# A change to a kernel

A Trainium2 kernel in Tile. Each change is traced through the code before it is run; then its result is given, and at the end why.

## The inputs

From the reference program:

~~~python
D_MODEL = 1024
BATCH = 1
SEQ = 512
DEPTH = 2
GRID_W = 64
CTX_LEN = 256
Q_BLOCK = 128
ROPE_BASE = 10000.0
EPS = 1e-6
A_HEADS = 4
A_HD = 64
A_VD = 2 * A_HD
B_HEADS = 8
B_NOPE = 64
B_ROPE = 32
B_QK = B_NOPE + B_ROPE
B_VD = 64
B_QLORA = 384
B_KVLORA = 256
POOL_WINDOWS = (2, 4, 8, 16)
POOL_GROUP = 128
C_WIDTH = len(POOL_WINDOWS) * POOL_GROUP
D_WIDTH = 512
N_BRANCH = 4
BRANCH_W = 512
D_FF = 4 * D_MODEL
IN_SIZES = (2 * A_HEADS * A_HD, 2 * A_HEADS * A_HD, A_HEADS * A_VD,
            B_QLORA, B_KVLORA, B_ROPE,
            C_WIDTH,
            D_WIDTH, D_WIDTH, D_WIDTH,
            N_BRANCH * D_MODEL)
D_IN = sum(IN_SIZES)
kernel_name = 'hybrid_parallel_gated_diffusion_block'
_drawn_inputs = setup_inputs
def setup_inputs(seed: int = 0) -> dict:
    key = jax.random.key(seed)
    ks = jax.random.split(key, 26)
    f32 = jnp.float32
    def nrm(k, shape, scale):
        return jax.random.normal(k, shape, f32) * scale
    def gain(k, shape, noise=0.05):
        return 1.0 + nrm(k, shape, noise)
    return {
        'x': nrm(ks[0], (BATCH, SEQ, D_MODEL), 1.0),
        'c': nrm(ks[1], (BATCH, D_MODEL), 1.0),
        'ctx': nrm(ks[2], (BATCH, CTX_LEN, D_MODEL), 1.0),
        'c_ctx': nrm(ks[3], (D_MODEL,), 1.0),
        'w_mod': nrm(ks[4], (DEPTH, D_MODEL, 6 * D_MODEL), D_MODEL ** -0.5),
        'b_mod': nrm(ks[5], (DEPTH, 6 * D_MODEL), 0.02),
        'g_norm1': gain(ks[6], (DEPTH, D_MODEL)),
        'g_norm2': gain(ks[7], (DEPTH, D_MODEL)),
        'w_in': nrm(ks[8], (DEPTH, D_MODEL, D_IN), D_MODEL ** -0.5),
        'gq_a': gain(ks[9], (DEPTH, A_HD)),
        'gk_a': gain(ks[10], (DEPTH, A_HD)),
        'lam_a': nrm(ks[11], (DEPTH, 4, A_HD), 0.1),
        'g_sub_a': gain(ks[12], (DEPTH, A_VD)),
        'g_cq': gain(ks[13], (DEPTH, B_QLORA)),
        'w_uq': nrm(ks[14], (DEPTH, B_QLORA, B_HEADS * B_QK), B_QLORA ** -0.5),
        'g_ckv': gain(ks[15], (DEPTH, B_KVLORA)),
        'w_ukv': nrm(ks[16], (DEPTH, B_KVLORA, B_HEADS * (B_NOPE + B_VD)), B_KVLORA ** -0.5),
        'gq_b': gain(ks[17], (DEPTH, B_QK)),
        'gk_b': gain(ks[18], (DEPTH, B_QK)),
        'w_pool': nrm(ks[19], (DEPTH, len(POOL_WINDOWS), POOL_GROUP, POOL_GROUP), POOL_GROUP ** -0.5),
        's_pool': gain(ks[20], (DEPTH, C_WIDTH), 0.1),
        'w_conv': nrm(ks[21], (DEPTH, 3, D_WIDTH), 3 ** -0.5),
        'w_branch': nrm(ks[22], (DEPTH, N_BRANCH, BRANCH_W, D_MODEL), BRANCH_W ** -0.5),
        'w_o': nrm(ks[23], (DEPTH, D_MODEL, D_MODEL), D_MODEL ** -0.5),
        'w_ff1': nrm(ks[24], (DEPTH, D_MODEL, D_FF), D_MODEL ** -0.5),
        'w_ff2': nrm(ks[25], (DEPTH, D_FF, D_MODEL), D_FF ** -0.5),
    }
def setup_inputs(seed=0):
    import zlib
    import numpy as np
    out = dict(_drawn_inputs(seed))
    spreads = {}
    factors = {'gq_a': 8.0,
     'gk_a': 8.0,
     'lam_a': 3.855,
     'g_sub_a': 4.611,
     'g_cq': 8.0,
     'g_ckv': 8.0,
     'gq_b': 8.0,
     'gk_b': 8.0}
    for name, (base, spread) in spreads.items():
        noise = np.random.default_rng([zlib.crc32(name.encode()), seed]).standard_normal(out[name].shape)
        drawn = base * np.exp(spread * noise) if base else spread * noise
        out[name] = jnp.asarray(drawn.astype(out[name].dtype))
    for name, factor in factors.items():
        out[name] = (out[name] * factor).astype(out[name].dtype)
    return out
~~~

## The kernel

This version passes the check below. Parts that the changes do not touch are left out, as marked.

~~~python
import math
from contextlib import ExitStack
import concourse.bass as bass
import concourse.tile as tile
from concourse import mybir
from concourse.masks import make_identity
from concourse._compat import with_exitstack
F32 = mybir.dt.float32
F32R = mybir.dt.float32r
I32 = mybir.dt.int32
AF = mybir.ActivationFunctionType
ALU = mybir.AluOpType
AX = mybir.AxisListType
DEPTH = 2
CT = 256
T = 768
# ... lines 17 to 29 stand in the diff
    hpool = pool("h", 16)
    gpool = pool("g", 24)
    xpool = pool("x", 8)
    wrp = pool("wr", 2)
    wpl = pool("w", 6)
# ... lines 35 to 41 stand in the diff
    psp = pool("psp", 1, space=bass.MemoryType.PSUM)
    ptp = pool("ptp", 2, space=bass.MemoryType.PSUM)
    uid = [0]
    def nm(s):
        uid[0] += 1
        return f"{s}_{uid[0]}"
    def g_tile(shape=(128, T), n="g"):
        return gpool.tile(list(shape), F32R, tag="g", name=nm(n))
    def tmp(shape=(128, 800), n="tmp"):
        return tpool.tile(list(shape), F32, tag="tmp", name=nm(n))
# ... lines 52 to 65 stand in the diff
        else:
            hi = wpl.tile([128, n], F32R, tag="w", name=nm("wh"))
            lo = wpl.tile([128, n], F32R, tag="w", name=nm("wl"))
        S.activation(hi, raw, AF.Copy)
        V.tensor_tensor(out=lo, in0=raw, in1=hi, op=ALU.subtract)
        return hi, lo
    def split_to(hi, lo, src):
# ... lines 73 to 79 stand in the diff
        V.tensor_scalar(y.bitcast(I32), v.bitcast(I32), -0.5, 1597463007.0, op0=ALU.mult, op1=ALU.add)
        for _ in range(3):
            V.tensor_tensor(out=t, in0=y, in1=y, op=ALU.mult)
            V.scalar_tensor_tensor(out=h, in0=t, scalar=-0.5, in1=v, op0=ALU.mult, op1=ALU.mult)
            V.scalar_tensor_tensor(out=y, in0=h, scalar=1.5, in1=y, op0=ALU.add, op1=ALU.mult)
        return y
# ... lines 86 to 107 stand in the diff
        V.tensor_scalar(thv, thv, 0.5, 0.5, op0=ALU.mult, op1=ALU.add)
        V.tensor_tensor(out=silu, in0=silu, in1=thv, op=ALU.mult)
    def mod_bias(l, ch, nv):
        m = mods[l][:, 8 * ch:8 * ch + 8, 0:nv]
        V.tensor_tensor(out=m, in0=m, in1=col(l, C_BM + 8 * ch, 8).unsqueeze(2).to_broadcast([128, 8, nv]), op=ALU.add)
# ... lines 113 to 124 stand in the diff
            PE.transpose(pt[:, 2 * j:2 * j + 2], row[0:2, j * 128:(j + 1) * 128], ident[0:2, 0:2])
        V.tensor_tensor(out=mods[l][:, 8 * ch:8 * ch + 8, :], in0=pt.rearrange("p (a b) -> p a b", b=2),
                        in1=col(l, C_BM + 8 * ch, 8).unsqueeze(2).to_broadcast([128, 8, 2]), op=ALU.add)
    def mod_chunk(l, ch):
        nv = 2 if l < DEPTH - 1 or ch < 2 else 1
# ... lines 130 to 142 stand in the diff
                for j in range(4):
                    PE.transpose(pt[:, j * 128:(j + 1) * 128], acc[v][:, (4 * h + j) * 128:(4 * h + j + 1) * 128], ident)
# ... lines 145 to 153 stand in the diff
            for i, (w, a) in enumerate(((wh, ah), (wh, al), (wl, ah))):
                for c0, c1, _ in segs(full):
                    PE.matmul(ps[:, CT + c0:CT + c1], lhsT=w[:, kt, col0:col0 + 128], rhs=a[:, c0:c1],
                              start=(kt == 0 and i == 0), stop=(kt == n - 1 and i == 2))
    def acc_square(x_t, ss, first, full):
        c0 = 0 if full else CT
# ... lines 160 to 165 left out
    def modnorm(l, x_t, ss, c_g, m0, full):
        t0 = 0 if full else 2
# ... lines 168 to 181 left out
        V.tensor_tensor(out=dg[:, t0:6, :], in0=ident.unsqueeze(1).to_broadcast([128, n, 128]),
                        in1=r.unsqueeze(2).to_broadcast([128, n, 128]), op=ALU.mult)
        R = mm()
        for c0, c1, _ in segs(full):
            PE.matmul(R[:, CT + c0:CT + c1], lhsT=ones, rhs=dg[:, c0 // 128:c1 // 128, :].rearrange("p a b -> p (a b)"),
                      start=True, stop=True)
        res = []
        for d in range(8):
# ... lines 190 to 195 left out
            for c0, c1, v in segs(full):
                sh = mods[l][:, 8 * m0 + d, v:v + 1]
                S.activation(hi[:, c0:c1], t[:, c0:c1], AF.Identity, bias=sh)
                V.scalar_tensor_tensor(out=lo[:, c0:c1], in0=t[:, c0:c1], scalar=sh, in1=hi[:, c0:c1].bitcast(F32),
                                       op0=ALU.add, op1=ALU.subtract)
            res.append((hi, lo))
# ... lines 202 to 212 stand in the diff
            def bc(o, n):
                return rw[:, r0 + o:r0 + o + n].unsqueeze(1).to_broadcast([128, 6, n])
            V.tensor_tensor(out=TA[:, 2 * i], in0=ra[:, 0], in1=bc(0, 64), op=ALU.mult)
            V.tensor_tensor(out=TA[:, 2 * i + 1, :, 0:32], in0=ra[:, 1, :, 0:32], in1=bc(32, 32), op=ALU.mult)
            V.tensor_tensor(out=TA[:, 2 * i + 1, :, 32:64], in0=ra[:, 1, :, 32:64], in1=bc(0, 32), op=ALU.mult)
        for i, r0 in enumerate((R_GQB + 64, R_GKB + 64)):
            def bc(o, n):
                return rw[:, r0 + o:r0 + o + n].unsqueeze(1).to_broadcast([128, 6, n])
            V.tensor_tensor(out=TB[:, 2 * i], in0=rb[:, 0], in1=bc(0, 32), op=ALU.mult)
            V.tensor_tensor(out=TB[:, 2 * i + 1, :, 0:16], in0=rb[:, 1, :, 0:16], in1=bc(16, 16), op=ALU.mult)
            V.tensor_tensor(out=TB[:, 2 * i + 1, :, 16:32], in0=rb[:, 1, :, 16:32], in1=bc(0, 16), op=ALU.mult)
        V.tensor_tensor(out=gno, in0=rw[:, R_GQB:R_GQB + 64], in1=rw[:, R_GKB:R_GKB + 64], op=ALU.mult)
        sm = st()
        for i in range(2):
            a = R_LAM + 128 * i
            V.tensor_tensor(out=rw[:, a:a + 64], in0=rw[:, a:a + 64], in1=rw[:, a + 64:a + 128], op=ALU.mult)
            V.tensor_reduce(sm[:, i:i + 1], rw[:, a:a + 64], axis=AX.X, op=ALU.add)
        S.activation(sm[:, 2:4], sm[:, 0:2], AF.Exp)
        li = 0.8 - 0.6 * math.exp(-0.3 * l)
        V.tensor_scalar(neglam, sm[:, 3:4], sm[:, 2:3], -li, op0=ALU.subtract, op1=ALU.add)
    def tokmm(ps, off, n, h, w, tt, passes_w):
        nk = len(h)
        sl = slice(tt * 128, tt * 128 + 128)
        for kt in range(nk):
# ... lines 237 to 251 left out
        res = [(g_tile(n="qkh"), g_tile(n="qkl")) for _ in range(2)]
# ... lines 253 to 285 left out
    def a_v(l, h1, hp):
        w = chunk_w(l, 4 + hp)
        res = [[None, None], [None, None]]
        for hf, tl in enumerate(halves(False)):
# ... lines 290 to 292 left out
            for hd in range(2):
                v = g_tile((128, 3, 2, 128), "va")
                src = ps[:, :768].rearrange("p (n c) -> p n c", c=256)[:, :, hd * 128:(hd + 1) * 128]
# ... lines 296 to 298 left out
    def scores(qh, ql, kh, kl, pr, t, nk):
        ps = psp.tile([128, 1024], F32, tag="s", name=nm("sc"))
# ... lines 301 to 309 stand in the diff
        S.activation(e[:, :nk], ps[:, :nk], AF.Exp, bias=s_[:, i:i + 1], accum_out=s_[:, i + 2:i + 3])
        return e
    def a_attn(l, q, k, v, head, ydr):
        t0 = 2 if l == DEPTH - 1 else 0
        ob = xt_tile(F32, (128, 6, 128), "ob")
        ms = st(16)
        r1 = st(16)
        for t in range(t0, 6):
            nk = CT if t < 2 else T
# ... lines 319 to 325 stand in the diff
            V.tensor_scalar(s_[:, 5:6], s_[:, 2:3], s_[:, 4:5], neglam, op0=ALU.mult, op1=ALU.mult)
            V.scalar_tensor_tensor(out=es[0][:, :nk], in0=es[1][:, :nk], scalar=s_[:, 5:6], in1=es[0][:, :nk],
# ... lines 328 to 331 left out
            for b0 in range(0, nt, 3):
                bn = min(3, nt - b0)
                pt = pst(bn * 128)
# ... lines 335 to 338 left out
            po = pst(256)
            for kt in range(nt):
                rhs = v[kt // 3][:, kt % 3].rearrange("p a b -> p (a b)")
                PE.matmul(po, lhsT=ph[:, kt, :], rhs=rhs, start=(kt == 0), stop=False)
# ... lines 343 to 350 stand in the diff
        r = rsqrt(ms[:, t0:6], n, 1.0 / 128)
# ... lines 352 to 365 stand in the diff
            return x[:, t0:t0 + n, a:b].unsqueeze(2).to_broadcast([128, n, g, b - a])
        V.tensor_tensor(out=rbuf[:, :, :, 0:16], in0=u[:, :, :, 16:32], in1=tb(GS, 0, 16), op=ALU.mult)
        V.tensor_tensor(out=rbuf[:, :, :, 16:32], in0=u[:, :, :, 0:16], in1=tb(GS, 16, 32), op=ALU.mult)
        V.tensor_tensor(out=u, in0=u, in1=tb(GC, 0, 32), op=ALU.mult)
        V.tensor_tensor(out=dst, in0=u, in1=rbuf, op=ALU.add)
# ... lines 371 to 377 left out
        cq = [(g_tile(n="cqh"), g_tile(n="cql")) for _ in range(3)]
# ... lines 379 to 403 left out
        ckv = [(g_tile(n="ckvh"), g_tile(n="ckvl")) for _ in range(2)]
# ... lines 405 to 429 left out
    def b_q(l, cq, g):
# ... lines 431 to 436 left out
        res = [(g_tile(n="bqh"), g_tile(n="bql")) for _ in range(4)]
        for p in range(1 if last else 0, 3):
# ... lines 439 to 451 left out
            def rb(a, n):
# ... lines 453 to 456 left out
            rope_b_apply(qn[:, :, :, 64:96], rr[:, 0], 2, 4, 0, 2 * p, rr[:, 1])
            for h2 in range(2):
# ... lines 459 to 470 stand in the diff
            return hi[:, kt * 256:(kt + 1) * 256], lo[:, kt * 256:(kt + 1) * 256]
        res = [(g_tile(n="bkh"), g_tile(n="bkl")) for _ in range(2)]
        vt = [g_tile((128, 6, 2, 64), "bv") for _ in range(2)]
        for hf, tl in enumerate(halves(False)):
            ps = mm()
            for j, tt in enumerate(tl):
                tokmm(ps, j * 256, 256, ckv, w, tt, None)
            p3 = ps[:, :768].rearrange("p (a f) -> p a f", f=128)
            sq = tmp((128, 6, 64))
            S.activation(sq, p3[:, :, 0:64], AF.Square)
            ss = st(16)
            V.tensor_reduce(ss[:, 0:6], sq, axis=AX.X, op=ALU.add)
            r = rsqrt(ss, 6, 1.0 / 64)
            kn = tmp((128, 6, 96))
            V.tensor_tensor(out=kn[:, :, 0:64], in0=p3[:, :, 0:64], in1=r.unsqueeze(2).to_broadcast([128, 6, 64]), op=ALU.mult)
            V.tensor_tensor(out=kn[:, :, 0:64], in0=kn[:, :, 0:64], in1=gno.unsqueeze(1).to_broadcast([128, 6, 64]), op=ALU.mult)
            S.activation(kn[:, :, 64:96].rearrange("p (n h) f -> p n h f", h=2),
                         krope[:, 3 * hf:3 * hf + 3, :].unsqueeze(2).to_broadcast([128, 3, 2, 32]), AF.Copy)
            for hd in range(2):
                v4 = p3.rearrange("p (n h) f -> p n h f", h=2)[:, :, hd, 64:128]
                vv = vt[hd][:, 3 * hf:3 * hf + 3]
                split_to(vv[:, :, 0, :], vv[:, :, 1, :], v4)
            for hd in range(2):
                pt = pst(384)
                for j in range(3):
                    PE.transpose(pt[:96, j * 128:(j + 1) * 128], kn[:, 2 * j + hd, :], ident)
                split_to(res[hd][0][:96, hf * 384:(hf + 1) * 384], res[hd][1][:96, hf * 384:(hf + 1) * 384], pt[:96, :])
# ... lines 498 to 504 stand in the diff
            nt = nk // 128
            nb = (nt + 2) // 3
            ph = [xt_tile(F32R, (128, 3, 256), "ph") for _ in range(nb)]
# ... lines 508 to 514 stand in the diff
                for b in range(nb):
                    bn = min(3, nt - 3 * b)
                    pt = pst(bn * 128)
# ... lines 518 to 521 left out
            po = pst(256)
            for kt in range(nt):
                for i, b in enumerate((ph, pl)):
                    PE.matmul(po, lhsT=v[:, kt].rearrange("p a b -> p (a b)"), rhs=b[kt // 3][:, kt % 3, :],
# ... lines 526 to 533 stand in the diff
    def pad_segs(full, a, b):
        return ([(0, CT, a)] if full else []) + [(CT, T, b)]
    def pool_branch(l, h1, g, ydr):
        full = l < DEPTH - 1
        wh, wl = dunit(l, g)
        ps = mm()
        dense(ps, wh, wl, 0, h1, full)
# ... lines 541 to 551 stand in the diff
        while w < 2 ** (g + 1):
# ... lines 553 to 564 left out
            ers = (784 - sh,)
# ... lines 566 to 573 stand in the diff
            split_to(dh[:, c0:c1], dl[:, c0:c1], sv)
        ps2 = mm()
        hi, lo = wload(wpool[l, :, g * 128:(g + 1) * 128], 128)
        dense(ps2, hi.unsqueeze(1), lo.unsqueeze(1), 0, [(dh, dl)], full)
# ... lines 578 to 584 stand in the diff
        wh, wl = dunit(l, 12 + i)
        ps = mm()
# ... lines 587 to 589 left out
        wh, wl = dunit(l, 8 + i)
        ps = mm()
# ... lines 592 to 600 stand in the diff
        y = tmp()
# ... lines 602 to 604 left out
        V.scalar_tensor_tensor(out=y[:, lo_:769], in0=u[:, lo_ + 1:770], scalar=wc(1), in1=y[:, lo_:769], op0=ALU.mult, op1=ALU.add)
        V.scalar_tensor_tensor(out=y[:, lo_:769], in0=u[:, lo_ + 2:771], scalar=wc(2), in1=y[:, lo_:769], op0=ALU.mult, op1=ALU.add)
        wh, wl = dunit(l, 4 + i)
        ps = mm()
# ... lines 609 to 615 stand in the diff
        wh, wl = dunit(l, 16 + 8 * n + d)
        ps = mm()
        dense(ps, wh, wl, 0, h1, full)
        gt = pdp.tile([128, T], F32, tag="pd", name=nm("gt"))
# ... lines 620 to 638 stand in the diff
        c0 = 0 if full else CT
# ... lines 640 to 652 stand in the diff
        early = [(n, d) for n in order for d in range(8)][:NG[l]]
        fill = [lambda i=i: conv_branch(l, h1, i, ydr) for i in range(4)]
        fill += [lambda g=g: pool_branch(l, h1, g, ydr) for g in range(4)]
        fill += [lambda n=n, d=d: gate_unit(l, h1, n, d, gdr) for n, d in early]
# ... lines 657 to 666 stand in the diff
            k = a_qk(l, h1, hp, 1)
            v = a_v(l, h1, hp)
# ... lines 669 to 694 stand in the diff
            ys = []
            for k in range(4):
# ... lines 697 to 707 stand in the diff
                ys.append((yh, yl))
            for dp in range(4):
# ... lines 710 to 712 left out
                for dd in range(2):
# ... lines 714 to 720 stand in the diff
                    dense(ps, wbh, wbl, dd * 128, ys, full)
                    if ni == 0:
                        acc[d] = xt_tile(n="acc")
# ... lines 724 to 729 left out
                    if ni == 3:
                        mh = g_tile(n="mh")
# ... lines 732 to 737 stand in the diff
        ss = pdp.tile([128, T], F32, tag="pd", name=nm("ss"))
        for d in range(8):
            hi, lo = wload(wo[l, d], 1024)
# ... lines 741 to 747 stand in the diff
            acc_square(x_t, ss, d == 0, full)
            x_cur.append(x_t)
        h2 = modnorm(l, x_cur, ss, C_G2, 3, full)
        acts = {}
        def ff1(f):
            hi, lo = wload(wff1[l, f], 1024)
# ... lines 754 to 758 left out
            ah = g_tile(n="ah")
# ... lines 760 to 765 stand in the diff
            ps = mm()
            dense(ps, hi.rearrange("p (k c) -> p k c", c=128), lo.rearrange("p (k c) -> p k c", c=128), 0,
                  [acts[8 * c + k] for k in range(8)], full)
# ... lines 769 to 779 stand in the diff
            if c < 3:
                for f in range(2):
# ... lines 782 to 792 stand in the diff
        return np.asarray(i[k], dtype=np.float32)
# ... lines 794 to 820 left out
        row = np.repeat(np.arange(8, dtype=np.float32), 64)
# ... lines 822 to 839 left out
def build(nc, shapes):
# ... lines 841 to 847 stand in the diff
    import concourse.bacc as _bacc
# ... lines 849 to 855 left out
~~~

## The check

Each version is built for the chip and then run in the instruction-level simulator with its race detector on. The run must end, and the outputs must be finite and agree with the reference within bounds. A version can fail by a data race, a semaphore race, a deadlock, NaN or inf, wrong values, a read of memory that it has not written, or a refusal by the build. The simulator fills memory that was never written with NaN and refuses most reads of bytes that still belong to an earlier tile. Tile gives a tile its slot at its first write; tiles of one tag take their slots in the order in which the code first writes them, while other ready work may be reordered; a deadlock over slots is found when the kernel is built.

## Change 1, to the kernel above

~~~diff
--- before.py
+++ after.py
@@ -17,13 +17,268 @@
 EPS = 1e-6
 C_BM, C_G1, C_G2, C_SP, C_WC, C_GCQ, C_GCKV, C_GS, NCOL = 0, 48, 56, 64, 68, 80, 83, 85, 86
 R_GQA, R_GKA, R_GQB, R_GKB, R_LAM, NROW = 0, 64, 128, 224, 320, 576
+LEAD = ({'A': (0.0, 0.95)},) * 2
 NG = (32, 32)
 FS = ((1, 1, 4, 4, 4, 4, 4, 4, 4, 4, 4, 4, 4, 4, 4),) * 2
+class _Rec:
+    def __init__(self, plan, eng, real):
+        self.plan, self.eng, self.real = plan, eng, real
+    def __getattr__(self, meth):
+        def f(*a, **k):
+            self.plan.rec(self.eng, getattr(self.real, meth), meth, a, k)
+        return f
+class Plan:
+    ENG = ('PE', 'ACT', 'DVE', 'POOL', 'SP')
+    def __init__(self):
+        self.ops = []
+        self.keys = []
+        self.phase_ops = {}
+        self.base = 0.0
+        self.stream = 'B'
+    def rec(self, eng, fn, meth, a, k):
+        i = len(self.ops)
+        ap0 = k['out'] if 'out' in k else a[0]
+        outs = [ap0] + ([k['accum_out']] if k.get('accum_out') is not None else [])
+        ins = [x for x in a[(0 if 'out' in k else 1):] if isinstance(x, bass.AP)]
+        ins += [v for n, v in k.items() if n not in ('out', 'accum_out') and isinstance(v, bass.AP)]
+        cost = self.cost(eng, meth, outs[0], ins, k)
+        self.ops.append([eng, fn, a, k, cost, outs, ins])
+        self.keys.append(0.0)
+        self.phase_ops.setdefault(self.stream, []).append(i)
+    def flush(self, span=None, lead=None):
+        tot = {s: sum(self.ops[i][4] for i in o if self.ops[i][0] == 'PE') for s, o in self.phase_ops.items()}
+        all_ = sum(tot.values())
+        for s, o in self.phase_ops.items():
+            t = 0.0
+            f = all_ / max(tot[s], 1.0)
+            off, sc = (lead or {}).get(s, (0.0, 1.0))
+            for i in o:
+                self.keys[i] = self.base + off * all_ + sc * t * f
+                if self.ops[i][0] == 'PE':
+                    t += self.ops[i][4]
+        self.base += all_
+        self.phase_ops = {}
+        self.stream = 'B'
+    @staticmethod
+    def free(ap):
+        n = 1
+        for _, c in ap.ap[1:]:
+            n *= c
+        return n
+    def cost(self, eng, meth, out, ins, k):
+        n = self.free(out)
+        if eng == 'PE':
+            if meth == 'transpose':
+                return 109.0 if n > 64 else 60.0
+            if ins[0].dtype == F32R:
+                return n / 2.4 + 3 if n >= 256 else 4 * n / 2.4
+            return max(853.0, 4 * n / 2.4)
+        if eng == 'ACT':
+            psum = any(x.space == bass.MemoryType.PSUM for x in ins[:1])
+            c = 0.833 * n + (52 if psum else 94)
+            c += 93.0 * (len(ins) - 1) + (93.0 if k.get('accum_out') is not None else 0)
+            return c
+        if eng == 'DVE':
+            psum = any(x.space == bass.MemoryType.PSUM for x in ins) or out.space == bass.MemoryType.PSUM
+            if meth == 'tensor_reduce':
+                return 1.04 * self.free(ins[0]) + 69
+            if meth == 'reciprocal':
+                return 6.4 * n + 69
+            if meth == 'tensor_tensor':
+                return 1.04 * n + 69
+            if meth == 'scalar_tensor_tensor':
+                return 1.04 * n + 69 + 60 * (len(ins) - 2)
+            return (1.04 if psum else 0.52) * n + 69 + 60 * (len(ins) - 1)
+        if eng == 'POOL':
+            return 1.0 * n + 80
+        return 500.0
+    @staticmethod
+    def region(ap):
+        t = ap.tensor
+        dims = list(ap.ap)
+        if ap.space == bass.MemoryType.DRAM:
+            hi = ap.offset + sum((c - 1) * s for s, c in dims) + 1
+            return 0, 1, ap.offset, hi
+        pitch = 1
+        for d in t.shape[1:]:
+            pitch *= d
+        p0, f0 = divmod(ap.offset, pitch)
+        f1 = f0 + sum((c - 1) * s for s, c in dims[1:]) + 1
+        if ap.space == bass.MemoryType.PSUM:
+            f0, f1 = f0 // 512 * 512, (f1 + 511) // 512 * 512
+        return p0, p0 + dims[0][1], f0, f1
+    def order(self):
+        import heapq
+        ops, n = self.ops, len(self.ops)
+        preds = [set() for _ in range(n)]
+        acc = {}
+        tiles = {}
+        for i, (eng, fn, a, k, cost, outs, ins) in enumerate(ops):
+            touched = set()
+            for w, aps in ((0, ins), (1, outs)):
+                for ap in aps:
+                    t = ap.tensor
+                    if not hasattr(t, 'tag'):
+                        continue
+                    nm_ = t.name
+                    r = self.region(ap)
+                    ws, rs = acc.setdefault(nm_, ([], []))
+                    for (q0, q1, g0, g1, j) in ws:
+                        if q0 < r[1] and r[0] < q1 and g0 < r[3] and r[2] < g1 and j != i:
+                            preds[i].add(j)
+                    if w:
+                        for (q0, q1, g0, g1, j) in rs:
+                            if q0 < r[1] and r[0] < q1 and g0 < r[3] and r[2] < g1 and j != i:
+                                preds[i].add(j)
+                    if nm_ not in touched:
+                        touched.add(nm_)
+                        if nm_ not in tiles:
+                            dram = ap.space == bass.MemoryType.DRAM
+                            tiles[nm_] = [None if dram else t.tag, t.tag_meta.bufs if not dram else 0, i, 0]
+                        tiles[nm_][3] += 1
+            for ap in ins:
+                if hasattr(ap.tensor, 'tag'):
+                    acc[ap.tensor.name][1].append((*self.region(ap), i))
+            for ap in outs:
+                if hasattr(ap.tensor, 'tag'):
+                    ws, rs = acc[ap.tensor.name]
+                    r = self.region(ap)
+                    if eng == 'PE':
+                        ws[:] = [x for x in ws if not (x[:4] == r)]
+                    ws.append((*r, i))
+        succ = [[] for _ in range(n)]
+        for i in range(n):
+            for j in preds[i]:
+                succ[j].append(i)
+        npred = [len(p) for p in preds]
+        tagq, tagfree, first = {}, {}, {}
+        optiles = [[] for _ in range(n)]
+        for nm_, (tag, bufs, f, c) in tiles.items():
+            if tag is None:
+                continue
+            if tag not in tagq:
+                tagq[tag] = []
+                tagfree[tag] = [0.0] * bufs
+            tagq[tag].append((f, nm_))
+            first.setdefault(f, []).append(nm_)
+        self.alloc = {i: [tiles[x][0] for x in v] for i, v in first.items()}
+        for tag in tagq:
+            tagq[tag].sort()
+            tagq[tag].reverse()
+        for i, (eng, fn, a, k, cost, outs, ins) in enumerate(ops):
+            s = set(ap.tensor.name for ap in outs + ins if hasattr(ap.tensor, 'tag'))
+            optiles[i] = [x for x in s if tiles[x][0] is not None]
+        left = {nm_: v[3] for nm_, v in tiles.items()}
+        lastuse = {}
+        ready_t = [0.0] * n
+        E = {e: j for j, e in enumerate(self.ENG)}
+        fut = [[] for _ in self.ENG]
+        rdy = [[] for _ in self.ENG]
+        tf = [0.0] * len(self.ENG)
+        dma_free = 0.0
+        res = []
+        def try_slots(i):
+            while first.get(i):
+                nm_ = first[i][-1]
+                tag = tiles[nm_][0]
+                q = tagq[tag]
+                if q[-1][1] != nm_ or not tagfree[tag]:
+                    return False
+                t = heapq.heappop(tagfree[tag])
+                ready_t[i] = max(ready_t[i], t)
+                q.pop()
+                first[i].pop()
+                if q and tagfree[tag]:
+                    wake.append(q[-1][0])
+            return True
+        wake = []
+        depok = [False] * n
+        def enqueue(i):
+            depok[i] = True
+            if try_slots(i):
+                heapq.heappush(fut[E[ops[i][0]]], (ready_t[i], i))
+        def drain():
+            while wake:
+                j = wake.pop()
+                if depok[j] and first.get(j):
+                    if try_slots(j):
+                        heapq.heappush(fut[E[ops[j][0]]], (ready_t[j], j))
+        for i in range(n):
+            if npred[i] == 0:
+                enqueue(i)
+        drain()
+        done = 0
+        while done < n:
+            best, be = None, -1
+            for e in range(len(self.ENG)):
+                if rdy[e]:
+                    c = tf[e]
+                elif fut[e]:
+                    c = max(tf[e], fut[e][0][0])
+                else:
+                    continue
+                if best is None or c < best:
+                    best, be = c, e
+            if be < 0:
+                stuck = [(t, q[-1]) for t, q in tagq.items() if q and not tagfree[t]]
+                raise RuntimeError(f'planner stuck at {done}/{n}: {stuck[:8]}')
+            while fut[be] and fut[be][0][0] <= best:
+                _, i = heapq.heappop(fut[be])
+                heapq.heappush(rdy[be], (self.keys[i], i))
+            _, i = heapq.heappop(rdy[be])
+            eng, cost = ops[i][0], ops[i][4]
+            start = best
+            tf[be] = start + cost
+            fin = start + cost
+            if eng == 'SP':
+                b = 4 * self.free(ops[i][5][0]) * ops[i][5][0].ap[0][1]
+                dma_free = max(dma_free, fin + 650) + b / 360.0
+                fin = dma_free + 900
+            res.append((start, i))
+            done += 1
+            for j in succ[i]:
+                je = ops[j][0]
+                if je == eng:
+                    lat = {'PE': 0.0, 'SP': 0.0}.get(eng, 60.0)
+                else:
+                    lat = 0.0 if eng == 'SP' else (360.0 if je == 'PE' else 180.0)
+                if fin + lat > ready_t[j]:
+                    ready_t[j] = fin + lat
+                npred[j] -= 1
+                if npred[j] == 0:
+                    enqueue(j)
+            for nm_ in optiles[i]:
+                lastuse[nm_] = max(lastuse.get(nm_, 0.0), fin)
+                left[nm_] -= 1
+                if left[nm_] == 0:
+                    tag = tiles[nm_][0]
+                    heapq.heappush(tagfree[tag], lastuse[nm_] + 150.0)
+                    if tagq[tag]:
+                        wake.append(tagq[tag][-1][0])
+            drain()
+        self.model_time = max(tf)
+        return res
+    def replay(self, tc):
+        res = sorted(self.order())
+        prev = {}
+        info = mybir.DependencyInfo(mybir.DependencyClass.NoSync, mybir.DependencyReason.DATA)
+        for _, i in res:
+            eng, fn, a, k = self.ops[i][:4]
+            ins = fn(*a, **k).ins
+            if eng in prev:
+                tc.add_manual_dep(ins, prev[eng][1], info, reason="engine order")
+            prev[eng] = (eng, ins.name)
+            for tag in self.alloc.get(i, ()):
+                if tag in prev and prev[tag][0] != eng:
+                    tc.add_manual_dep(ins, prev[tag][1], info, reason="slot order")
+                prev[tag] = (eng, ins.name)
 @with_exitstack
 def tile_block(ctx, tc, xT, ccol, wmod, cols, rows, wqkv, wcq, wckv, wuq, wukv, wpool,
                wdense, wbr, wo, wff1, wff2, rope_a, rope_b, edges, out):
     nc = tc.nc
-    V, S, PE = nc.vector, nc.scalar, nc.tensor
+    plan = Plan()
+    V, S, PE = _Rec(plan, 'DVE', nc.vector), _Rec(plan, 'ACT', nc.scalar), _Rec(plan, 'PE', nc.tensor)
+    G, SP = _Rec(plan, 'POOL', nc.gpsimd), _Rec(plan, 'SP', nc.sync)
     def pool(name, bufs=1, **kw):
         return ctx.enter_context(tc.tile_pool(name=name, bufs=bufs, **kw))
     cpool = pool("const")
@@ -35,7 +290,7 @@
     epool = pool("e", 3)
     tpool = pool("tmp", 4)
     pdp = pool("pd", 3)
-    stp = pool("st", 16)
+    stp = pool("st", 12)
     nwp = pool("nw", 2)
     dpool = pool("d", 1, space=bass.MemoryType.DRAM)
     pmm = pool("pmm", 2, space=bass.MemoryType.PSUM)
@@ -52,14 +307,16 @@
     def xt_tile(dt=F32, shape=(128, T), n="xx"):
         return xpool.tile(list(shape), dt, tag="x", name=nm(n))
     def st(n=16):
-        return stp.tile([128, n], F32, tag="st", name=nm("st"))
+        return stp.tile([128, n], F32, tag="st" + plan.stream, name=nm("st"))
     def mm():
         return pmm.tile([128, 1024], F32, tag="mm", name=nm("mm"))
     def pst(cols_):
+        if plan.stream == 'B':
+            return mm()[:, 0:cols_]
         return ptp.tile([128, cols_], F32, tag="pt", name=nm("pst"))
     def wload(src, n, in_g=False):
         raw = wrp.tile([128, n], F32, tag="wr", name=nm("wr"))
-        nc.sync.dma_start(raw, src)
+        SP.dma_start(raw, src)
         if in_g:
             hi = g_tile((128, n), "wgh")
             lo = g_tile((128, n), "wgl")
@@ -73,7 +330,7 @@
         S.activation(hi, src, AF.Copy)
         V.tensor_tensor(out=lo, in0=src, in1=hi, op=ALU.subtract)
     def rsqrt(ss, n, scale):
-        nw = nwp.tile([128, 4, 32], F32, tag="nw", name=nm("nw"))
+        nw = nwp.tile([128, 4, 16], F32, tag="nw" + plan.stream, name=nm("nw"))
         v, y, t, h = (nw[:, i, :n] for i in range(4))
         for a, b, s_ in ([(0, n, scale)] if isinstance(scale, float) else scale):
             V.tensor_scalar(nw[:, 0, a:b], ss[:, a:b], s_, EPS, op0=ALU.mult, op1=ALU.add)
@@ -86,22 +343,22 @@
     ident = cpool.tile([128, 128], F32, name="ident")
     make_identity(nc, ident)
     ones = cpool.tile([128, 128], F32, name="ones")
-    nc.gpsimd.memset(ones, 1.0)
+    G.memset(ones, 1.0)
     ctile = cpool.tile([128, DEPTH, NCOL], F32, name="ctile")
-    nc.sync.dma_start(ctile, cols)
+    SP.dma_start(ctile, cols)
     TA = cpool.tile([128, 4, 6, 64], F32, name="TA")
     TB = cpool.tile([128, 4, 6, 32], F32, name="TB")
     gno = cpool.tile([128, 64], F32, name="gno")
     neglam = cpool.tile([128, 1], F32, name="neglam")
     krope = cpool.tile([128, 6, 32], F32, name="krope")
     edge = cpool.tile([128, 4, 2, 8], F32, name="edge")
-    nc.sync.dma_start(edge, edges)
+    SP.dma_start(edge, edges)
     mods = [cpool.tile([128, 48, 2], F32, name=f"mod{l}") for l in range(DEPTH)]
     def col(l, c, n=1):
         return ctile[:, l, c:c + n]
     silu = cpool.tile([128, 8, 2], F32, name="silu")
     def make_silu():
-        nc.sync.dma_start(silu, ccol)
+        SP.dma_start(silu, ccol)
         th = st(16)
         thv = th.rearrange("p (a b) -> p a b", b=2)
         S.activation(thv, silu, AF.Tanh, scale=0.5)
@@ -113,12 +370,12 @@
     def mod_chunk_pe(l, ch):
         ps = mm()
         for kt in range(8):
-            raw = wrp.tile([128, 1024], F32, tag="wr", name=nm("wm"))
-            nc.sync.dma_start(raw, wmod[l, kt * 128:(kt + 1) * 128, ch * 1024:(ch + 1) * 1024])
+            raw = wpl.tile([128, 1024], F32, tag="w", name=nm("wm"))
+            SP.dma_start(raw, wmod[l, kt * 128:(kt + 1) * 128, ch * 1024:(ch + 1) * 1024])
             for h in range(2):
                 PE.matmul(ps[0:2, h * 512:(h + 1) * 512], lhsT=silu[:, kt, :], rhs=raw[:, h * 512:(h + 1) * 512],
                           start=(kt == 0), stop=(kt == 7))
-        row = wpl.tile([128, 1024], F32, tag="w", name=nm("mrow"))
+        row = wrp.tile([128, 1024], F32, tag="wr", name=nm("mrow"))
         S.activation(row[0:2, :], ps[0:2, :], AF.Copy)
         pt = pst(16)
         for j in range(8):
@@ -130,13 +387,15 @@
         acc = [wpl.tile([128, 1024], F32, tag="w", name=nm("macc")) for _ in range(nv)]
         for kt in range(8):
             raw = wrp.tile([128, 1024], F32, tag="wr", name=nm("wm"))
-            nc.sync.dma_start(raw, wmod[l, kt * 128:(kt + 1) * 128, ch * 1024:(ch + 1) * 1024])
+            SP.dma_start(raw, wmod[l, kt * 128:(kt + 1) * 128, ch * 1024:(ch + 1) * 1024])
             for v in range(nv):
                 if kt == 0:
                     V.tensor_scalar(acc[v], raw, silu[:, kt, v:v + 1], None, op0=ALU.mult)
                 else:
                     V.scalar_tensor_tensor(out=acc[v], in0=raw, scalar=silu[:, kt, v:v + 1], in1=acc[v],
                                            op0=ALU.mult, op1=ALU.add)
+            if kt < 7:
+                yield
         for v in range(nv):
             for h in range(2):
                 pt = pst(512)
@@ -145,9 +404,18 @@
                 V.tensor_reduce(mods[l][:, 8 * ch + 4 * h:8 * ch + 4 * h + 4, v],
                                 pt.rearrange("p (a b) -> p a b", b=128), axis=AX.X, op=ALU.add)
         mod_bias(l, ch, nv)
+        yield
+    modq = []
+    def mod_step(n=1):
+        for _ in range(n):
+            while modq:
+                if next(modq[0], 0) == 0:
+                    modq.pop(0)
+                    continue
+                break
     def segs(full):
         return ([(0, CT, 1)] if full else []) + [(CT, T, 0)]
-    def dense(ps, wh, wl, col0, acts, full, wcols=128):
+    def dense(ps, wh, wl, col0, acts, full):
         n = len(acts)
         for kt in range(n):
             ah, al = acts[kt]
@@ -202,11 +470,11 @@
         return res
     def tables(l):
         rw = tmp((128, NROW), "rw")
-        nc.sync.dma_start(rw, rows[l:l + 1, :].partition_broadcast(128))
+        SP.dma_start(rw, rows[l:l + 1, :].partition_broadcast(128))
         ra = tmp((128, 2, 6, 64), "ra")
-        nc.sync.dma_start(ra, rope_a)
+        SP.dma_start(ra, rope_a)
         rb = tmp((128, 2, 6, 32), "rb")
-        nc.sync.dma_start(rb, rope_b)
+        SP.dma_start(rb, rope_b)
         V.tensor_scalar(rw[:, R_GQA:R_GQA + 64], rw[:, R_GQA:R_GQA + 64], 0.125, None, op0=ALU.mult)
         V.tensor_scalar(rw[:, R_GQB:R_GQB + 96], rw[:, R_GQB:R_GQB + 96], float(96 ** -0.5), None, op0=ALU.mult)
         for i, r0 in enumerate((R_GQA, R_GKA)):
@@ -301,9 +569,9 @@
         for i, (a, b) in enumerate(((qh, kh), (qh, kl), (ql, kh))):
             for c0, c1 in ((0, min(nk, 512)), (512, nk)):
                 if c1 > c0:
-                    ins = PE.matmul(ps[:, c0:c1], lhsT=a[pr, t * 128:t * 128 + 128], rhs=b[pr, c0:c1],
-                                    start=(i == 0), stop=(i == 2))
-        return ps, ins.ins
+                    PE.matmul(ps[:, c0:c1], lhsT=a[pr, t * 128:t * 128 + 128], rhs=b[pr, c0:c1],
+                              start=(i == 0), stop=(i == 2))
+        return ps
     def softmax_exp(ps, nk, s_, i):
         V.tensor_reduce(s_[:, i:i + 1], ps[:, :nk], axis=AX.X, op=ALU.max, negate=True)
         e = epool.tile([128, T], F32, tag="e", name=nm("e"))
@@ -319,7 +587,7 @@
             s_ = st(16)
             es = []
             for j in range(2):
-                ps, _ = scores(q[0], q[1], k[0], k[1], slice(64 * j, 64 * j + 64), t, nk)
+                ps = scores(q[0], q[1], k[0], k[1], slice(64 * j, 64 * j + 64), t, nk)
                 es.append(softmax_exp(ps, nk, s_, j))
             V.reciprocal(s_[:, 4:5], s_[:, 3:4])
             V.reciprocal(r1[:, t:t + 1], s_[:, 2:3])
@@ -343,8 +611,7 @@
                 PE.matmul(po, lhsT=pl[:, kt, :], rhs=rhs, start=False, stop=(kt == nt - 1))
             S.activation(ob[:, t, :], po[:, 128:256], AF.Copy)
             V.tensor_tensor(out=ob[:, t, :], in0=po[:, 0:128], in1=ob[:, t, :], op=ALU.add)
-            jk = tmp((128, 128))
-            S.activation(jk, ob[:, t, :], AF.Square, accum_out=ms[:, t:t + 1])
+            S.activation(po[:, 128:256], ob[:, t, :], AF.Square, accum_out=ms[:, t:t + 1])
         n = 6 - t0
         V.tensor_tensor(out=ms[:, t0:6], in0=ms[:, t0:6], in1=r1[:, t0:6], op=ALU.mult)
         V.tensor_tensor(out=ms[:, t0:6], in0=ms[:, t0:6], in1=r1[:, t0:6], op=ALU.mult)
@@ -352,14 +619,14 @@
         V.tensor_tensor(out=r, in0=r, in1=r1[:, t0:6], op=ALU.mult)
         V.tensor_tensor(out=ob[:, t0:6, :], in0=ob[:, t0:6, :], in1=r.unsqueeze(2).to_broadcast([128, n, 128]), op=ALU.mult)
         li = 0.8 - 0.6 * math.exp(-0.3 * l)
-        yt = tmp()
+        yt = xt_tile(n="yt")
         for b0 in range(t0, 6, 3 if t0 == 0 else 2):
             bn = 3 if t0 == 0 else 2
             pt = pst(bn * 128)
             for b in range(bn):
                 PE.transpose(pt[:, b * 128:(b + 1) * 128], ob[:, b0 + b, :], ident)
             V.tensor_scalar(yt[:, b0 * 128:(b0 + bn) * 128], pt, col(l, C_GS), 1.0 - li, op0=ALU.mult, op1=ALU.mult)
-        nc.scalar.dma_start(ydr[0][head][:, t0 * 128:T], yt[:, t0 * 128:T])
+        SP.dma_start(ydr[0][head][:, t0 * 128:T], yt[:, t0 * 128:T])
     def rope_b_apply(dst, u, n, g, tab, t0, rbuf):
         GC, GS = TB[:, 2 * tab], TB[:, 2 * tab + 1]
         def tb(x, a, b):
@@ -459,12 +726,12 @@
                 pt = pst(512)
                 for hh in range(2):
                     for j in range(2):
-                        ins = PE.transpose(pt[:96, hh * 256 + j * 128:hh * 256 + (j + 1) * 128], qn[:, j, 2 * h2 + hh, :], ident)
+                        PE.transpose(pt[:96, hh * 256 + j * 128:hh * 256 + (j + 1) * 128], qn[:, j, 2 * h2 + hh, :], ident)
                 for hh in range(2):
                     q_ = res[2 * h2 + hh]
                     split_to(q_[0][:96, p * 256:(p + 1) * 256], q_[1][:96, p * 256:(p + 1) * 256],
                              pt[:96, hh * 256:(hh + 1) * 256])
-        return res, ins.ins
+        return res
     def b_kv(l, ckv, hp):
         hi, lo = wload(wukv[l, hp // 2, :, (hp % 2) * 512:(hp % 2 + 1) * 512], 512)
         def w(kt):
@@ -498,7 +765,7 @@
         return res, vt
     def b_attn(l, q, k, v, head, ydr):
         t0 = 1 if l == DEPTH - 1 else 0
-        yt = tmp()
+        yt = xt_tile(n="yt")
         hs = slice((head % 2) * 64, (head % 2) * 64 + 64)
         for pr in range(t0, 3):
             nk = CT if pr == 0 else T
@@ -508,7 +775,7 @@
             pl = [xt_tile(F32R, (128, 3, 256), "pl") for _ in range(nb)]
             for j in range(2):
                 s_ = st(16)
-                ps, gate = scores(q[0], q[1], k[0], k[1], slice(0, 96), 2 * pr + j, nk)
+                ps = scores(q[0], q[1], k[0], k[1], slice(0, 96), 2 * pr + j, nk)
                 e = softmax_exp(ps, nk, s_, 0)
                 V.reciprocal(s_[:, 4:5], s_[:, 2:3])
                 V.tensor_scalar(e[:, :nk], e[:, :nk], s_[:, 4:5], None, op0=ALU.mult)
@@ -526,8 +793,7 @@
                               start=(kt == 0 and i == 0), stop=(kt == nt - 1 and i == 1))
             S.activation(yt[:, pr * 256:(pr + 1) * 256], po, AF.Copy)
         for i in range(2):
-            nc.scalar.dma_start(ydr[1][head // 2][i, hs, t0 * 256:T], yt[64 * i:64 * i + 64, t0 * 256:T])
-        return gate
+            SP.dma_start(ydr[1][head // 2][i, hs, t0 * 256:T], yt[64 * i:64 * i + 64, t0 * 256:T])
     def dunit(l, ct):
         hi, lo = wload(wdense[l, ct], 1024)
         return hi.rearrange("p (k c) -> p k c", c=128), lo.rearrange("p (k c) -> p k c", c=128)
@@ -541,11 +807,11 @@
         s_ = pdp.tile([128, 800], F32, tag="pd", name=nm("pool"))
         lo_ = 0 if full else 272
         if full:
-            nc.gpsimd.memset(s_[:, 0:8], 0.0)
-            nc.gpsimd.memset(s_[:, 264:280], 0.0)
+            G.memset(s_[:, 0:8], 0.0)
+            G.memset(s_[:, 264:280], 0.0)
         else:
-            nc.gpsimd.memset(s_[:, 272:280], 0.0)
-        nc.gpsimd.memset(s_[:, 792:800], 0.0)
+            G.memset(s_[:, 272:280], 0.0)
+        G.memset(s_[:, 792:800], 0.0)
         for c0, c1, o in pad_segs(full, 8, 280):
             S.activation(s_[:, o:o + c1 - c0], ps[:, CT + c0:CT + c1], AF.Copy)
         w, end = 1, 800
@@ -566,8 +832,8 @@
         for e0 in ers:
             eR = s_[:, e0:e0 + 8]
             V.tensor_tensor(out=eR, in0=eR, in1=edge[:, g, 1, :], op=ALU.mult)
-        dh = xt_tile(F32R, n="dh")
-        dl = xt_tile(F32R, n="dl")
+        dh = wpl.tile([128, T], F32R, tag="w", name=nm("dh"))
+        dl = wpl.tile([128, T], F32R, tag="w", name=nm("dl"))
         for c0, c1, o in pad_segs(full, 8 - sh, 280 - sh):
             sv = s_[:, o:o + c1 - c0]
             V.scalar_tensor_tensor(out=sv, in0=sv, scalar=1.0 / w, in1=ps[:, CT + c0:CT + c1], op0=ALU.mult, op1=ALU.subtract)
@@ -578,7 +844,7 @@
         c0 = 0 if full else CT
         y = tmp()
         S.activation(y[:, c0:T], ps2[:, CT + c0:1024], AF.Copy, scale=col(l, C_SP + g))
-        nc.scalar.dma_start(ydr[2][g][:, c0:T], y[:, c0:T])
+        SP.dma_start(ydr[2][g][:, c0:T], y[:, c0:T])
     def conv_branch(l, h1, i, ydr):
         full = l < DEPTH - 1
         c0 = 0 if full else CT
@@ -592,9 +858,9 @@
         dense(ps, wh, wl, 0, h1, full)
         u = pdp.tile([128, 800], F32, tag="pd", name=nm("cu"))
         if full:
-            nc.gpsimd.memset(u[:, 0:1], 0.0)
-        nc.gpsimd.memset(u[:, 257:258], 0.0)
-        nc.gpsimd.memset(u[:, 770:771], 0.0)
+            G.memset(u[:, 0:1], 0.0)
+        G.memset(u[:, 257:258], 0.0)
+        G.memset(u[:, 770:771], 0.0)
         for a, b, o in pad_segs(full, 1, 258):
             V.tensor_tensor(out=u[:, o:o + b - a], in0=ps[:, CT + a:CT + b], in1=px[:, a:b], op=ALU.mult)
         lo_ = 0 if full else 257
@@ -609,7 +875,7 @@
         dense(ps, wh, wl, 0, h1, full)
         for a, b, o in pad_segs(full, 0, 257):
             V.tensor_tensor(out=y[:, o:o + b - a], in0=ps[:, CT + a:CT + b], in1=y[:, o:o + b - a], op=ALU.mult)
-            nc.scalar.dma_start(ydr[3][i][:, a:b], y[:, o:o + b - a])
+            SP.dma_start(ydr[3][i][:, a:b], y[:, o:o + b - a])
     def gate_unit(l, h1, n, d, gdr):
         full = l < DEPTH - 1
         c0 = 0 if full else CT
@@ -620,19 +886,18 @@
         S.activation(gt[:, c0:], ps[:, CT + c0:1024], AF.Tanh, scale=0.5)
         if gdr is None:
             return gt
-        nc.scalar.dma_start(gdr[n][d][:, c0:], gt[:, c0:])
-    E = mybir.EngineType
-    ctx.enter_context(tc.manual_schedule(engines={E.SP}))
+        SP.dma_start(gdr[n][d][:, c0:], gt[:, c0:])
     make_silu()
-    for ch in (1, 0):
-        mod_chunk_pe(0, ch)
+    tables(0)
     x_cur = []
     ss = pdp.tile([128, T], F32, tag="pd", name="ss0")
     for d in range(8):
         x_t = xt_tile()
-        nc.sync.dma_start(x_t, xT[d])
+        SP.dma_start(x_t, xT[d])
         acc_square(x_t, ss, d == 0, True)
         x_cur.append(x_t)
+    for ch in (1, 0):
+        mod_chunk_pe(0, ch)
     x_src = [xT[d] for d in range(8)]
     for l in range(DEPTH):
         full = l < DEPTH - 1
@@ -640,13 +905,12 @@
         ydr = [[dpool.tile([2, 128, T] if n == 1 else [128, T], F32, tag=f"y{l}{n}{k}", name=f"y{l}{n}{k}") for k in range(4)]
                for n in range(4)]
         gdr = [[dpool.tile([128, T], F32, tag=f"g{l}{n}{k}", name=f"g{l}{n}{k}") for k in range(8)] for n in range(4)]
-        tables(l)
         h1 = modnorm(l, x_cur, ss, C_G1, 0, True)
         if l > 0:
             x_src = []
             for d in range(8):
                 dt_ = dpool.tile([128, T], F32, tag=f"xs{l}{d}", name=f"xs{l}{d}")
-                nc.scalar.dma_start(dt_[:, c0:T], x_cur[d][:, c0:T])
+                SP.dma_start(dt_[:, c0:T], x_cur[d][:, c0:T])
                 x_src.append(dt_)
         x_cur = []
         order = (1, 0, 2, 3)
@@ -657,10 +921,12 @@
         nfill = len(fill)
         slots = FS[l]
         def do_fill(i):
-            with tc.high_priority(offset=-20000):
-                while fill and (nfill - len(fill)) < nfill * sum(slots[:i + 1]) / sum(slots):
-                    fill.pop(0)()
-        step = 0
+            while fill and (nfill - len(fill)) < nfill * sum(slots[:i + 1]) / sum(slots):
+                fill.pop(0)()
+                mod_step()
+        if full:
+            modq.extend([mod_chunk(l, ch) for ch in range(2, 6)])
+        plan.flush()
         qkv = []
         for hp in range(2):
             q = a_qk(l, h1, hp, 0)
@@ -669,26 +935,24 @@
             qkv += [(q[0], k[0], v[0]), (q[1], k[1], v[1])]
             do_fill(hp)
         for h in range(4):
+            plan.stream = 'A'
             a_attn(l, *qkv[h], h, ydr)
+            plan.stream = 'B'
             do_fill(2 + h)
-            if l == 0:
-                mod_chunk(0, 2 + h)
         cq, ckv = b_latent(l, h1)
         do_fill(6)
         for g in range(2):
-            if g == 0:
-                q, gate = b_q(l, cq, g)
-            else:
-                with tc.issue_after(gate):
-                    q, gate = b_q(l, cq, g)
+            q = b_q(l, cq, g)
             for i in range(2):
-                with tc.issue_after(gate):
-                    k, v = b_kv(l, ckv, 2 * g + i)
+                k, v = b_kv(l, ckv, 2 * g + i)
                 do_fill(7 + 4 * g + 2 * i)
+                plan.stream = 'A'
                 for hd in range(2):
-                    gate = b_attn(l, q[2 * i + hd], k[hd], v[hd], 4 * g + 2 * i + hd, ydr)
+                    b_attn(l, q[2 * i + hd], k[hd], v[hd], 4 * g + 2 * i + hd, ydr)
+                plan.stream = 'B'
                 do_fill(8 + 4 * g + 2 * i)
         do_fill(99)
+        plan.flush(lead=LEAD[l])
         acc = [None] * 8
         mrg = [None] * 8
         for ni, n in enumerate(order):
@@ -697,11 +961,11 @@
                 yr = tmp()
                 if n == 1:
                     y2 = tmp()
-                    nc.sync.dma_start(yr[:, c0:T], ydr[n][k][0, :, c0:T])
-                    nc.sync.dma_start(y2[:, c0:T], ydr[n][k][1, :, c0:T])
+                    SP.dma_start(yr[:, c0:T], ydr[n][k][0, :, c0:T])
+                    SP.dma_start(y2[:, c0:T], ydr[n][k][1, :, c0:T])
                     V.tensor_tensor(out=yr[:, c0:T], in0=yr[:, c0:T], in1=y2[:, c0:T], op=ALU.add)
                 else:
-                    nc.sync.dma_start(yr[:, c0:T], ydr[n][k][:, c0:T])
+                    SP.dma_start(yr[:, c0:T], ydr[n][k][:, c0:T])
                 yh = g_tile(n="yh")
                 yl = g_tile(n="yl")
                 split_to(yh[:, c0:], yl[:, c0:], yr[:, c0:T])
@@ -714,7 +978,7 @@
                     d = 2 * dp + dd
                     if (n, d) in early:
                         gt = pdp.tile([128, T], F32, tag="pd", name=nm("gt"))
-                        nc.sync.dma_start(gt[:, c0:], gdr[n][d][:, c0:])
+                        SP.dma_start(gt[:, c0:], gdr[n][d][:, c0:])
                     else:
                         gt = gate_unit(l, h1, n, d, None)
                     ps = mm()
@@ -732,6 +996,8 @@
                         ml = g_tile(n="ml")
                         split_to(mh[:, c0:], ml[:, c0:], acc[d][:, c0:])
                         mrg[d] = (mh, ml)
+        mod_step(99)
+        plan.flush()
         m2 = st(16)
         nv = 2 if full else 1
         V.tensor_scalar(m2.rearrange("p (a b) -> p a b", b=2)[:, :, 0:nv], mods[l][:, 16:24, 0:nv], 0.5, None, op0=ALU.mult)
@@ -741,7 +1007,7 @@
             ps = mm()
             dense(ps, hi.rearrange("p (k c) -> p k c", c=128), lo.rearrange("p (k c) -> p k c", c=128), 0, mrg, full)
             x_t = xt_tile()
-            nc.sync.dma_start(x_t[:, c0:], x_src[d][:, c0:T])
+            SP.dma_start(x_t[:, c0:], x_src[d][:, c0:T])
             for a, b, v_ in segs(full):
                 V.scalar_tensor_tensor(out=x_t[:, a:b], in0=ps[:, CT + a:CT + b], scalar=m2[:, 2 * d + v_:2 * d + v_ + 1],
                                        in1=x_t[:, a:b], op0=ALU.mult, op1=ALU.add)
@@ -760,6 +1026,7 @@
             al = g_tile(n="al")
             split_to(ah[:, c0:], al[:, c0:], a[:, c0:T])
             acts[f] = (ah, al)
+            mod_step()
         ss = None if not full else pdp.tile([128, T], F32, tag="pd", name=nm("ss"))
         def ff2(c, d):
             hi, lo = wload(wff2[l, c, d], 1024)
@@ -769,11 +1036,15 @@
             for a, b, v_ in segs(full):
                 V.scalar_tensor_tensor(out=x_cur[d][:, a:b], in0=ps[:, CT + a:CT + b], scalar=mods[l][:, 40 + d, v_:v_ + 1],
                                        in1=x_cur[d][:, a:b], op0=ALU.mult, op1=ALU.add)
+            mod_step()
             if c == 3:
                 if full:
                     acc_square(x_cur[d], ss, d == 0, True)
                 else:
-                    nc.scalar.dma_start(out[d], x_cur[d][:, CT:])
+                    SP.dma_start(out[d], x_cur[d][:, CT:])
+        if full:
+            tables(l + 1)
+            modq.extend([mod_chunk(l + 1, ch) for ch in range(6)])
         for f in range(8):
             ff1(f)
         for c in range(4):
@@ -782,11 +1053,11 @@
                     ff1(8 * (c + 1) + f)
             for d in range(8):
                 ff2(c, d)
-                if full and c < 3 and d in (3, 7):
-                    mod_chunk(1, 2 * c + d // 4)
             if c < 3:
                 for f in range(2, 8):
                     ff1(8 * (c + 1) + f)
+        plan.flush()
+    plan.replay(tc)
 def _prep(i):
     import numpy as np
     def A(k):
@@ -841,7 +1112,7 @@
     import concourse.tile as _tile
     args = [nc.dram_tensor(f"in_{k}_dram", list(shapes[k]), F32, kind="ExternalInput").ap() for k in _ORDER]
     o = nc.dram_tensor("out_0_dram", [8, 128, 512], F32, kind="ExternalOutput").ap()
-    with _tile.TileContext(nc) as tc:
+    with _tile.TileContext(nc, schedule_with_timeline_sim=True) as tc:
         tile_block(tc, *args, o)
 def kernel(**inputs):
     import numpy as _np
~~~

### Trace

1. The diff, in order.
   - `_Rec` and `Plan`: engine calls are recorded, ordered by a list scheduler, then issued by `replay`, with `add_manual_dep` edges per engine and per tag.
   - `stp` goes 16 to 12; `st` and `nw` tags gain a stream suffix; `nw` shrinks from 32 to 16 columns.
   - `pst` outside stream A takes an `mm` slot.
   - `mod_chunk_pe`: `raw` moves to tag w, `row` to wr. `mod_chunk` becomes a generator driven by `mod_step`.
   - DMAs go through `SP`, including stores that were on the scalar queue; memsets go through `G`.
   - `scores`, `b_q` and `b_attn` no longer return gates.
   - `a_attn`: the Square junk goes to `po[:, 128:256]`; both attentions' `yt` move to tag x; pool's `dh`, `dl` move to tag w.
   - `tables` moves ahead; `manual_schedule`, `high_priority` and `issue_after` go; `plan.flush` and `plan.replay` come in; `schedule_with_timeline_sim=True`.

2. Does the reordering keep data order? In `order`, an input looks up `ws`, an output looks up `ws` and `rs`, by tile name and box, so RAW, WAW and WAR give `preds`. For PE, `ws[:] = [x for x in ws if not (x[:4] == r)]` drops a writer only when the new op with the same box already has it as predecessor, so the chain stays transitive. PSUM boxes round to 512 columns, which is one fp32 bank. Inputs are found positionally and by keyword, so `scalar=sh`, `bias=sh`, `scale=col(...)` and the positional `silu[:, kt, v:v + 1]` all count. An in-place output is listed in both sets, with `j != i`. A successor's `ready_t` is at least the predecessor's `fin`, and costs are positive, so sorting by start is topological. Semaphores are then made by Tile from the replayed stream, not by the plan.

3. What is issued outside the plan? `make_identity(nc, ident)` runs at once, before any replayed op, and writes `ident`; the plan sees only reads of it. Inputs such as `xT` have no `tag` and are read only. DRAM scratch tiles carry tags and get `None`, so they join the dependencies but not the slots. Store before load on `ydr` and `gdr` is therefore kept, although both are now on one queue; the Trainium skill's DMA page says that one queue does not order a read after a write, but the tracked DRAM tile makes the wait.

4. Can the planner or the build stick over slots? Each tag's queue is in record order. Take the lowest unissued op: its predecessors are done, only earlier tiles of its tag hold slots, and the ones whose uses all came earlier have been freed. It therefore gets its slot whenever record order alone never has more live tiles than `bufs`. The replay order obeys the same releases (start at least last use plus 150), and the engine and tag edges follow it, so they close no cycle. What remains is live counts in record order.

5. Tag w, 6 slots. `mod_chunk` holds `acc` (2 with nv = 2) across its yields. During a pool fill: `wh`, `wl` end after the first `dense`; then `dh`, `dl`; then `hi`, `lo`. Even counted together that is 2 + 2 + 2 + 2 = 8, but `wh` and `wl` are dead before `dh` is written, leaving 6 at most. That is exactly full and not over. In `mod_chunk_pe`, the raws turn over one by one; `row` is one wr tile of 2.

6. Tag mm, 2 slots of two banks. `b_kv` holds `ps` and takes one `pst(384)` at a time: 2. `mod_chunk_pe` holds `ps`, then `pt`: 2. `pool_branch` holds `ps`, and its last reader is recorded before `ps2`. `mod_chunk` runs after a fill returned, or in `ff1` and `ff2` after their `ps` was read, with its `pst(512)` one after another. `modnorm` and `b_latent` have left-out lines; no printed line takes a third. PSUM totals 4 + 2 + 2 = 8 banks, as before. Slices `pt[:, ...]` and `pt.rearrange` of the 512 or 16 columns are whole.

7. Tag x, 8 slots. `a_attn` holds `ob`, its probability tiles and `yt`. In `b_attn` for T, `nb` = 2, so 2 `ph` + 2 `pl` + `yt` = 5. The 8 x tiles are dead by then: layer 0 uses them up to `modnorm`, layer 1 also stores them to `dt_`. The merge's eight `acc` come after all `yt` stores. Tag tmp: `tables` holds 3 of 4.

8. Space: `st` goes from 16 × 64 = 1024 bytes to 24 × 64 = 1536; `nw` from 2 × 512 to 4 × 256, equal. Adding up: h 49152, g 73728, x 24576, wr 8192, w 24576, e 9216, tmp 12800, pd 9600, nw 1024, constants about 13072, st 1536, in all about 227472 of 229376 bytes. That is tight, and above the skill's 208 KiB usable figure; but the passing version by the same sum stood at 226960, so that carveout is evidently not binding here. The growth of 512 bytes leaves less than 1900.

9. Is `nw` at 16 wide enough? `modnorm` and `a_attn` use at most 6, `b_kv` 6; `a_qk` with three tiles of four 64-wide groups would be 12, `b_q` 16. The statistics come from `st(16)` in the printed lines. The `b_latent` call is left out.

10. Are all modulation chunks recorded before use? `next(modq[0], 0) == 0` is false for a yielded None, so a step advances one stage; exhaustion pops and goes on. Each chunk yields 7 + 1 times, and bias precedes the last yield. Layer 0, chunks 2 to 5: 4 × 8 = 32 steps are needed, and the 40 fills, each with a `mod_step()`, finish them before `m2` reads columns 16 to 23. Layer 1: 6 × 8 = 48 steps are needed, and 32 `ff1` plus 32 `ff2` give 64. `modnorm` of layer 1 finds them written.

11. `tables(1)` is recorded in layer 0's feed-forward, after every layer 0 reader of `TA`, `TB`, `gno` and `neglam`; WAR edges hold its writes. `tables(0)` precedes the first use.

12. `S.activation(po[:, 128:256], ob[:, t, :], AF.Square, accum_out=...)`: ScalarE may write fp32 to PSUM, as the Trainium skill's PSUM page states, and `po` was already read into `ob`. The next tile starts with `start=True`, so stale bits do not matter. A bank clash with DVE's read of `po[:, 0:128]` is closed by the `ob` dependency: that op writes `ob`, which Square reads.

13. Stream A tiles: `stA` has at most `ms`, `r1`, `s_` and few more live of 12; `nwA` one. `po` is a `pt` slot, 2 of them, with the transposes between.

14. Weighing: no fault follows from the printed lines. The riskiest access is the pool fill's `hi`, `lo` beside the long-lived `acc` in tag w, closed by `wh` and `wl` dying at the first `dense`. What stays open is the builder's handling of the manual edges and timeline option, and the left-out `mm` and `rsqrt` users. The forecast is a pass.

Verdict before the run: it passes the check (chance of passing: 77 in 100).

### Result

The version deadlocked.

~~~text
DeadlockException: Deadlock detected!
Tile cu_334_497 (needed by I-4023, InstMemset from kernel.py::267) is waiting for a slot of tag 'pd' of pool 'pd' (bufs=3); all of that tag's slots are held by cu_151_314, cu_237_400, cu_318_481.
Tile wm_39_154 (needed by I-4140, InstDMACopy from kernel.py::267) is waiting for a slot of tag 'w' of pool 'w' (bufs=6); all of that tag's slots are held by wm_33_148, wm_34_149, wm_35_150, wm_36_151, wm_37_152, wm_38_153.
If the tiles on a line above must be live at the same time, raise bufs= for their tag or give some of them another tag.
  line 1123, in kernel: build(nc, {k: v.shape for k, v in d.items()})
  line 1115, in build: with _tile.TileContext(nc, schedule_with_timeline_sim=True) as tc:
~~~

## Trying a fix

The message blocks `cu_334_497` on `pd`, held by three other `cu` tiles, and `wm_39_154` on `w`, held by six raws of the second `mod_chunk_pe`. In `order`, only the op stored at tile index 2 asks for a slot. The memsets of `u[:, 257:258]` and `u[:, 770:771]` overlap no earlier box, so they have no `preds` and start near time 0, before their tile has a slot. `replay` issues them there, and they become the real first writes. Likely `ss0` then gets no `pd` slot, the statistics stall, and through engine order so do the `mrow` copy, its transposes and the matmuls that free `wm_33_148`. A repair must put each tile's slot-taking op before all its other ops. Doing so in `order` also covers the pool memsets and second-bank matmuls; reordering memsets would not.

~~~diff
--- before.py
+++ after.py
@@ -136,4 +136,6 @@
                             dram = ap.space == bass.MemoryType.DRAM
                             tiles[nm_] = [None if dram else t.tag, t.tag_meta.bufs if not dram else 0, i, 0]
+                        if tiles[nm_][2] != i:
+                            preds[i].add(tiles[nm_][2])
                         tiles[nm_][3] += 1
             for ap in ins:
~~~

Every op on a tile now starts after the op that was granted its slot, so the replayed first write is the planned one and the tag edges sit on it. The replay then never has more live tiles than `bufs`. The new edges all point back in record order, so they close no cycle, and no tile or byte is added. Remaining risks are a record-order count over `bufs` in left-out lines, the space total near the limit, and a fault hidden behind the deadlock. Chance of passing: 83 in 100.

The patched version passed the check.

The run confirms that the deadlock is gone; the patched version was not run on a chip. The patch cures the fault for the check and keeps the planner. It gives up some overlap in the plan: disjoint writes to one tile, DRAM scratch tiles included, which take no slot, now wait for its first op. The path through `ss0`, and the assignment of the six raws to the second `mod_chunk_pe`, rest on left-out lines and were not tested separately.

## Why change 1 failed

Tile gives a slot at the first write that is issued, as the statement of the check says. A planner that accounts for slots must therefore take each one at the op that it issues first on that tile; overlap of boxes settles the order of data and leaves this open. Before the change there was no planner, and these lines reached Tile in the order of the code, with the memset of the first columns in front.

On a chip. The build stops while the instructions are being ordered, so no program exists and nothing reaches a chip.

The trace in hindsight. Step 4 went wrong: "The replay order obeys the same releases". It assumed that the first recorded op on a tile is also the first one replayed, and argued only from record order and live counts. Step 2 had just established that predecessors come from overlapping boxes, but tested that solely for data order. It never asked about two writes to one tile that do not overlap. Step 14's "no fault follows from the printed lines" fails with step 4.

The printed lines showed the gap: `try_slots` returns True for any op without a `first` entry, and a memset has no input that could hold it back. No step counted the slots of tag `pd`; step 8 only summed its bytes.

Step 14 named tag `w` as the riskiest place. The patched version passes with the use of `w` unchanged, so its number of slots was not the fault.

To carry over. When a hand-written scheduler reorders instructions over tile slots, check that it takes each tile's slot at the op that it issues first on that tile. Where it fixes that op in advance, every other op on the tile, including writes to disjoint columns with no inputs such as memsets, must be ordered after it.
